# A change to a kernel

A Trainium2 kernel in Tile. Each change is traced through the code before it is run; then its result is given, and at the end why.

## The inputs

From the reference program:

~~~python
D_MODEL = 1024
BATCH = 1
SEQ = 512
DEPTH = 2
GRID_W = 64
CTX_LEN = 256
FOUR_GROUPS = 4
FOUR_GC = D_MODEL // 8
FOUR_WIDTH = FOUR_GROUPS * FOUR_GC
NA_HEADS = 8
NA_HEAD_DIM = D_MODEL // 16
NA_WIDTH = NA_HEADS * NA_HEAD_DIM
NA_WIN_ROWS = 8
NA_WIN_COLS = 16
POOL_SIZES = (2, 4, 8, 16)
POOL_GC = D_MODEL // len(POOL_SIZES)
MLP_HIDDEN = 4 * D_MODEL
N_MOD = 6
RMS_EPS = 1e-6
N_EVEN = (DEPTH + 1) // 2
N_ODD = DEPTH // 2
kernel_name = "hybrid_fnet_natten_pool_dit_block"
_drawn_inputs = setup_inputs
def setup_inputs(seed: int = 0) -> dict:
    key = jax.random.key(seed)
    ks = jax.random.split(key, 20)
    f32 = jnp.float32
    n = lambda k, s: jax.random.normal(k, s, f32)
    return {
        "x": n(ks[0], (BATCH, SEQ, D_MODEL)),
        "c": n(ks[1], (BATCH, D_MODEL)),
        "ctx": n(ks[2], (BATCH, CTX_LEN, D_MODEL)),
        "c_ctx": n(ks[3], (D_MODEL,)),
        "w_mod": n(ks[4], (DEPTH, D_MODEL, N_MOD * D_MODEL)) * D_MODEL ** -0.5,
        "b_mod": n(ks[5], (DEPTH, N_MOD * D_MODEL)) * 0.02,
        "norm1_g": 1.0 + 0.02 * n(ks[6], (DEPTH, D_MODEL)),
        "norm2_g": 1.0 + 0.02 * n(ks[7], (DEPTH, D_MODEL)),
        "w_in_even": n(ks[8], (N_EVEN, D_MODEL, FOUR_WIDTH + 3 * NA_WIDTH)) * D_MODEL ** -0.5,
        "w_four": n(ks[9], (N_EVEN, FOUR_GROUPS, FOUR_GC, FOUR_GC)) * FOUR_GC ** -0.5,
        "q_norm_g": 1.0 + 0.02 * n(ks[10], (N_EVEN, NA_HEAD_DIM)),
        "k_norm_g": 1.0 + 0.02 * n(ks[11], (N_EVEN, NA_HEAD_DIM)),
        "rpb": 0.1 * n(ks[12], (N_EVEN, NA_HEADS, 2 * NA_WIN_ROWS - 1, 2 * NA_WIN_COLS - 1)),
        "w_out_even": n(ks[13], (N_EVEN, FOUR_WIDTH + NA_WIDTH, D_MODEL)) * (FOUR_WIDTH + NA_WIDTH) ** -0.5,
        "w_pool": n(ks[14], (N_ODD, len(POOL_SIZES), POOL_GC, POOL_GC)) * POOL_GC ** -0.5,
        "pool_scale": 1.0 + 0.1 * n(ks[15], (N_ODD, D_MODEL)),
        "w_mlp1": n(ks[16], (DEPTH, D_MODEL, MLP_HIDDEN)) * D_MODEL ** -0.5,
        "w_mlp2": n(ks[17], (DEPTH, MLP_HIDDEN, D_MODEL)) * MLP_HIDDEN ** -0.5,
    }
def setup_inputs(seed=0):
    import zlib
    import numpy as np
    out = dict(_drawn_inputs(seed))
    spreads = {}
    factors = {'norm1_g': 6.137, 'norm2_g': 2.75, 'q_norm_g': 8.0, 'k_norm_g': 8.0, 'rpb': 8.0}
    for name, (base, spread) in spreads.items():
        noise = np.random.default_rng([zlib.crc32(name.encode()), seed]).standard_normal(out[name].shape)
        drawn = base * np.exp(spread * noise) if base else spread * noise
        out[name] = __import__('jax').numpy.asarray(drawn.astype(out[name].dtype))
    for name, factor in factors.items():
        out[name] = (out[name] * factor).astype(out[name].dtype)
    return out
~~~

## The kernel

This version passes the check below. Parts that the changes do not touch are left out, as marked.

~~~python
from contextlib import ExitStack
import numpy as np
import concourse.bass as bass
import concourse.tile as tile
from concourse import mybir
from concourse._compat import with_exitstack
F32 = mybir.dt.float32
F32R = mybir.dt.float32r
AF = mybir.ActivationFunctionType
ALU = mybir.AluOpType
AX = mybir.AxisListType
PSUM = bass.MemoryType.PSUM
DRAM = bass.MemoryType.DRAM
P = 128
D = 1024
KT = D // P
N = 512
L = 256
H = 8
HID = 4096
HALF = 256
EPS = 1e-6
NEG = -1.0e30
C_ID = 0
C_ONE = 128
C_MASK = 256
C_W = 400
BANDS = [(0, 0, 120), (112, 120, 232), (224, 232, 344), (336, 344, 456), (384, 456, 512)]
BAND_W = 288
@with_exitstack
def body(ctx: ExitStack, tc: tile.TileContext, x, c, cx, c_ctx, w_mod, b_mod, norm1_g, norm2_g,
# ... lines 32 to 34 left out
    cp = ctx.enter_context(tc.tile_pool(name="cp", bufs=1))
    tp = ctx.enter_context(tc.tile_pool(name="tp", bufs=4))
    pp = ctx.enter_context(tc.tile_pool(name="pp", bufs=1, space=PSUM))
    dp = ctx.enter_context(tc.tile_pool(name="dp", bufs=1, space=DRAM))
    PB = {"s": 3, "t": 2, "m": 3}
    uid = [0]
    def nm(s):
        uid[0] += 1
        return f"{s}_{uid[0]}"
    def small(s, w):
        return cp.tile([P, w], F32, tag=nm("c" + s), name=nm(s))
    def tmp(s, w, bufs=4):
        return tp.tile([P, w], F32, tag=f"{s}{w}", name=nm(s), bufs=bufs)
    def bank(tag, s):
        return pp.tile([P, 512], F32, tag=tag, name=nm(s), bufs=PB[tag])
    class Slots:
        def __init__(self, stack, name, sizes):
            self.p = stack.enter_context(tc.tile_pool(name=name, bufs=1))
            self.sizes = sizes
        def __call__(self, tag, s, dt=F32, shape=(P, 512)):
            return self.p.tile(list(shape), dt, tag=tag, name=nm(s), bufs=self.sizes[tag])
    pe = [0.0]
    jobs = []
    def later(fn, after=0.0):
        jobs.append((pe[0] + after, fn))
    def tick():
        for i, (t, fn) in enumerate(jobs):
            if t <= pe[0]:
                jobs.pop(i)
                fn()
                break
        W.beat()
    def flush():
        while jobs:
            jobs.pop(0)[1]()
    def split(src, hi, lo, eng=None):
        nc.scalar.copy(hi, src)
        (eng or nc.vector).tensor_tensor(lo, src, hi.bitcast(F32), op=ALU.subtract)
    def mm3(ps, lh, ll, rh, rl, start, stop):
        nc.tensor.matmul(ps, lh, rh, start=start, stop=False)
        nc.tensor.matmul(ps, lh, rl, start=False, stop=False)
        nc.tensor.matmul(ps, ll, rh, start=False, stop=stop)
        pe[0] += 3 * ps.shape[-1] / 2400.0
    hp = ctx.enter_context(tc.tile_pool(name="hp", bufs=1))
    HT = hp.tile([P, KT, N], F32, name="h")
    hT = [HT[:, k, :] for k in range(KT)]
    sil = small("sil", 16)
    mv = {}
    class Feed:
        def __init__(self, nr):
            self.nr = nr
            self.raws = Slots(ctx, "wr", {"wr": nr})
            self.items, self.loaded, self.out = [], 0, 0
            self.wait = {"w": [], "m": []}
            self.last, self.gap = 0.0, 2.5
            self.halves, self.ready = [], {}
            self.fin = None
        def pool(self, stack, name, nh):
            self.halves.append([Slots(stack, name, {"wh": nh, "wl": nh}), nh])
        def w(self, key, src, a, b):
            self.items.append(["w", key, src, (P, a, b), None, 0.0])
        def m(self, l, v):
            for k in range(KT):
                src = w_mod[l, P * k:P * (k + 1), D * v:D * (v + 1)].unsqueeze(1)
                yield ["m", (l, v, k), src, (P, 1, D), None, 0.0]
        def load(self, n=None):
            while self.loaded < len(self.items) and self.out < self.nr and (n is None or n > 0):
                it = self.items[self.loaded]
                it[4] = self.raws("wr", "wr", shape=it[3])
                nc.sync.dma_start(it[4], it[2])
                it[5] = pe[0]
                self.wait[it[0]].append(it)
                self.loaded += 1
                self.out += 1
                if n is not None:
                    n -= 1
        def one(self, kind, auto=True, eng=None):
            if not self.wait[kind]:
                return False
            _, key, _, shape, raw, _ = it = self.wait[kind][0]
            if kind == "w":
                room = [h for h in self.halves if h[1] > 0]
                if not room:
                    return False
                h = max(room, key=lambda e: e[1])
                h[1] -= 1
                hi, lo = h[0]("wh", "wh", F32R, shape), h[0]("wl", "wl", F32R, shape)
                split(raw, hi, lo, eng)
                self.ready[key] = (hi, lo, h)
            else:
                self.mac(key, raw)
            it[4] = None
            self.wait[kind].pop(0)
            self.out -= 1
            if auto:
                self.load()
            return True
        def beat(self):
            for kind in ("w", "m"):
                if self.wait[kind] and pe[0] - self.wait[kind][0][5] > 4.0:
                    if kind == "w":
                        self.one("w")
                    elif self.wait["m"][0][1][2] == 0 and self.fin:
                        pass
                    elif pe[0] - self.last > self.gap:
                        self.one("m")
                        self.last = pe[0]
        def get(self, key):
            while key not in self.ready:
                r = self.one("w") or self.one("m")
                assert r, key
            return self.ready[key][0:2]
        def done(self, key):
            self.ready.pop(key)[2][1] += 1
        def mac(self, key, w):
            l, v, k = key
            if k == 0:
                if self.fin:
                    self.finish()
                self.acc = tp.tile([P, D], F32, tag="macc", name=nm("macc"), bufs=1)
                nc.vector.tensor_scalar(self.acc, w[:, 0, :], sil[:, k:k + 1], None, op0=ALU.mult)
            else:
                nc.vector.scalar_tensor_tensor(self.acc, w[:, 0, :], sil[:, k:k + 1], self.acc, op0=ALU.mult, op1=ALU.add)
            if k == KT - 1:
                self.fin = (l, v)
                later(lambda: self.fin == (l, v) and self.finish(), 3.5)
        def finish(self):
            (l, v), self.fin = self.fin, None
            ps = bank("t", "pmv")
            for g in range(4):
                nc.tensor.matmul(ps[32 * g:32 * g + 32, 0:256], ones[:, 0:32], self.acc[:, 256 * g:256 * g + 256],
                                 start=True, stop=True, tile_position=(0, 32 * g))
            ms = tp.tile([P, 256], F32, tag="ms", name=nm("ms"), bufs=2)
            nc.vector.tensor_copy(ms, ps[:, 0:256])
            later(lambda: self.columns(l, v, ms), 1.5)
        def columns(self, l, v, ms):
            pt = bank("t", "pmvt")
            for b in range(2):
                nc.tensor.transpose(pt[:, 128 * b:128 * b + 128], ms[:, 128 * b:128 * b + 128], ident)
            r = small(f"mv{l}{v}", 8)
            nc.vector.tensor_tensor(r.rearrange("p (g b) -> p g b", g=4),
                                    pt[:, 0:256].rearrange("p (b g e) -> p g b e", b=2, g=4)[:, :, :, 0],
                                    bcol(l, v).rearrange("p (g b) -> p g b", g=4), op=ALU.add)
            if v == 4:
                nc.vector.scalar_tensor_tensor(r, r, 1.0, g2col[l], op0=ALU.add, op1=ALU.mult)
            if v == 1:
                nc.vector.scalar_tensor_tensor(r, r, 1.0, g1col[l], op0=ALU.add, op1=ALU.mult)
            if (l, v) == (1, 2):
                nc.vector.tensor_tensor(r, r, psc, op=ALU.mult)
            mv[l, v] = r
    W = Feed(4)
    W.pool(ctx, "wx", 5)
    O = Slots(ctx, "ox", {"o": 10})
    mix = ctx.enter_context(ExitStack())
    A = Slots(mix, "ax", {"a": 22})
    ph1 = mix.enter_context(ExitStack())
    B = Slots(ph1, "bx", {"b": 27, "ft": 1})
    wif = w_in[0].rearrange("(k p) n -> p k n", p=P)
    wof = w_out[0].rearrange("(k p) n -> p k n", p=P)
    def in_piece(name, col, q):
        W.w((name, q), wif[:, 2 * q:2 * q + 2, col:col + 512], 2, 512)
# ... lines 196 to 200 left out
    def some(src, n):
        for _ in range(n):
            if src:
                W.items.append(src.pop(0))
    for q in range(4):
        in_piece("kc", 1024, q)
# ... lines 207 to 215 left out
    for hf in range(2):
# ... lines 217 to 224 left out
    kc = cp.tile([P, C_W], F32, name="kc")
    nc.sync.dma_start(kc, kconst)
    ident = kc[:, C_ID:C_ID + P]
    ones = kc[:, C_ONE:C_ONE + P]
    rb = B("b", "rb", shape=(96, P))
    xn = [[B("b", "xn") for _ in range(2)] for _ in range(4)]
    for t in range(4):
        for hf in range(2):
# ... lines 233 to 235 left out
    def chunk_load(j):
        res = []
        for q in range(4):
            for v in range(2):
                t = A("a", "wm", shape=(P, 2, 256))
                nc.sync.dma_start(t, w_mod[0, 256 * q:256 * (q + 1), D * v + 256 * j:D * v + 256 * (j + 1)].rearrange(
                    "(k p) n -> p k n", p=P))
                res.append(t)
        return res
    ch = [chunk_load(0)]
    W.load(2)
    ch.append(chunk_load(1))
    W.load(2)
    eps = small("eps", 1)
    nc.vector.memset(eps, EPS)
    sst = B("b", "sst", shape=(P, KT, 32))
    nc.gpsimd.memset(sst, 0.0)
    pc = bank("t", "pcol")
    nc.tensor.transpose(pc[:, 0:32], ra, ident[0:32, 0:32])
# ... lines 255 to 258 left out
    nc.scalar.activation(se, ca[:, 0:16], AF.Exp, scale=-1.0)
    nc.vector.tensor_scalar(se, se, 1.0, None, op0=ALU.add)
    nc.vector.reciprocal(se, se)
    warm = small("warm", 1)
# ... lines 263 to 265 left out
    def rstd_cols(ss, n, w):
        r = tmp("rcol", n)
        nc.scalar.activation(r, ss, AF.Sqrt, bias=eps, scale=1.0 / w)
        nc.vector.reciprocal(r, r)
        return r
    def rows(r, n):
        ps = bank("t", "prow")
        for j in range(n):
            nc.tensor.transpose(ps[:, j * P:(j + 1) * P], r[:, j:j + 1].to_broadcast([P, P]), ident)
        return ps
    def nat_rstd(tiles):
        n = len(tiles)
        ss = tp.tile([P, 2, n], F32, tag=f"ssn{n}", name=nm("ssn"), bufs=1)
        for t in range(n):
            for hf in range(2):
                sq = B("b", "sq")
                nc.scalar.activation(sq, tiles[t][hf], AF.Square, accum_out=ss[:, hf, t:t + 1])
        nc.vector.tensor_tensor(ss[:, 0, :], ss[:, 0, :], ss[:, 1, :], op=ALU.add)
        return rstd_cols(ss[:, 0, :], n, D)
    for t in range(4):
# ... lines 286 to 295 left out
    def bcol(l, v):
        return cb[:, 48 * l + 8 * v:48 * l + 8 * v + 8]
# ... lines 298 to 300 left out
    def make_nt(n):
        for _ in range(n):
            nt.append(B("b", "nt"))
            nc.vector.tensor_tensor(nt[-1], hT[len(nt) - 1], rx, op=ALU.mult)
    make_nt(2)
    md = [cp.tile([P, 2, 2, 2], F32, name=f"md{j}") for j in range(4)]
    def mod_sum(j):
        wv = ch[j]
        ps = bank("t", "pmod")
        for m in range(4):
            for g in range(4):
                v, k = g % 2, 2 * m + g // 2
                nc.tensor.matmul(ps[32 * g:32 * g + 32, 0:256], sst[:, k, :], wv[2 * m + v][:, k % 2, :],
                                 start=(m == 0), stop=(m == 3), tile_position=(0, 32 * g))
        ms = tp.tile([P, 256], F32, tag="ms", name=nm("ms"), bufs=2)
        nc.vector.tensor_copy(ms, ps[:, 0:256])
        return ms
    def mod_cols(j, ms):
        pt = bank("t", "pmodt")
        for b in range(2):
            nc.tensor.transpose(pt[:, 128 * b:128 * b + 128], ms[:, 128 * b:128 * b + 128], ident)
        t = md[j]
        v = pt[:, 0:256].rearrange("p (b g e) -> p b g e", b=2, g=4)
        nc.vector.tensor_tensor(t, v[:, :, 0:2, 0:2], cb[:, 0:16].rearrange("p (v b) -> p b v", v=2)[:, 2 * j:2 * j + 2, :]
                                .unsqueeze(3).to_broadcast([P, 2, 2, 2]), op=ALU.add)
        nc.vector.tensor_tensor(t, t, v[:, :, 2:4, 0:2], op=ALU.add)
        nc.vector.scalar_tensor_tensor(t[:, :, 1, :], t[:, :, 1, :], 1.0,
                                       g1col[0][:, 2 * j:2 * j + 2].unsqueeze(2).to_broadcast([P, 2, 2]),
                                       op0=ALU.add, op1=ALU.mult)
    def md_cols(k, e):
        t = md[k // 2]
        return t[:, k % 2, 1, e:e + 1], t[:, k % 2, 0, e:e + 1]
    def to_tiles(ap):
        return ap.rearrange("p (i r c) -> p i r c", i=4, r=8)
    def from_grid(ap):
        return ap.rearrange("p (r i c) -> p i r c", r=8, i=4)
    uh, ul = [None] * KT, [None] * KT
    def make_u(k):
        sc, sh = md_cols(k, 0)
        uh[k], ul[k], u = B("b", "uh", F32R), B("b", "ul", F32R), B("b", "u")
        nc.scalar.activation(to_tiles(uh[k]), from_grid(nt[k]), AF.Identity, bias=sh, scale=sc)
        nc.vector.tensor_scalar(to_tiles(u), from_grid(nt[k]), sc, sh, op0=ALU.mult, op1=ALU.add)
        nc.vector.tensor_tensor(ul[k], u, uh[k].bitcast(F32), op=ALU.subtract)
    def u_mm(ps, piece, k, t):
        hi, lo = piece
        ts = slice(t * P, (t + 1) * P)
        mm3(ps, uh[k][:, ts], ul[k][:, ts], hi[:, k % 2, :], lo[:, k % 2, :], k == 0, k == KT - 1)
    kps = [bank("m", "pk"), bank("m", "pk"), bank("m", "pk"), bank("s", "pk")]
    vps = [bank("s", "pv"), bank("s", "pv")]
    cn = [[None, None], [None, None]]
    def after_mod(j):
        make_u(2 * j)
        if j:
            W.one("w", False)
        make_u(2 * j + 1)
        W.one("w", False)
    mod_cols(0, mod_sum(0))
    W.one("w", False, nc.gpsimd)
    ch.append(chunk_load(2))
    after_mod(0)
    W.load(2)
    make_nt(6)
    def step(j, between=None):
        kp = W.get(("k", j))
        if j == 0:
            for a, b in ((uh, 0), (ul, 0), (uh, 1)):
                for t in range(4):
                    nc.tensor.matmul(kps[t], a[0][:, t * P:(t + 1) * P], kp[b][:, 0, :], start=(a is uh and b == 0),
                                     stop=False)
        else:
            for t in range(4):
                u_mm(kps[t], kp, 2 * j, t)
        if between:
            between(0)
        if j < 3:
            ms = mod_sum(j + 1)
            if j == 0:
                ch.append(chunk_load(3))
        for t in range(4):
            u_mm(kps[t], kp, 2 * j + 1, t)
            if t == 0 and j < 3:
                mod_cols(j + 1, ms)
            if between and t % 2:
                between(1 + t // 2)
        W.done(("k", j))
        vp = W.get(("v", j))
        for k in (2 * j, 2 * j + 1):
            for t in range(2):
                u_mm(vps[t], vp, k, t)
            if between:
                between(3 + k % 2)
        if j < 3:
            after_mod(j + 1)
# ... lines 394 to 396 left out
        for hf in range(2):
# ... lines 398 to 417 left out
    def head_squares(pss):
        res = [A("a", "hsq") for _ in pss]
        for sq, ps in zip(res, pss):
            nc.scalar.activation(sq, ps, AF.Square)
        return res
    def head_sums(sqs):
        n = len(sqs)
        ss = tmp("hss", n * H, 2)
        for t, sq in enumerate(sqs):
            nc.vector.tensor_reduce(ss[:, t * H:(t + 1) * H], sq.rearrange("p (h d) -> p h d", h=H), axis=AX.X, op=ALU.add)
        return rstd_cols(ss, n * H, 64)
    def head_rstd(pss):
        return head_sums(head_squares(pss))
    def heads(ap):
        return ap.rearrange("p (h d) -> p h d", d=64)
    def normed(dst, ps, r, t):
        nc.vector.tensor_tensor(heads(dst), heads(ps), r[:, t * H:(t + 1) * H].unsqueeze(2).to_broadcast([P, H, 64]),
                                op=ALU.mult)
    def stacked(ps, r, t):
        kn = B("b", "kn")
        normed(kn, ps, r, t)
        res = []
        for a in range(2):
            s = O("o", "ks", F32R, (P, 4, 2, 64))
            src = heads(kn)[:, 4 * a:4 * a + 4, :]
            nc.scalar.copy(s[:, :, 0, :], src)
            nc.gpsimd.tensor_tensor(s[:, :, 1, :], src, s[:, :, 0, :].bitcast(F32), op=ALU.subtract)
            res.append(s)
        return res
    kT = [None] * H
    kcT = [None] * H
    def k_columns(h):
        ps = bank("t", "pkt")
        for t in range(4):
            s = ks[t][h // 4][:, h % 4].rearrange("p a d -> p (a d)")
            nc.tensor.transpose(ps[:, t * P:(t + 1) * P], s.bitcast(F32), ident)
        kT[h] = A("a", "kT", F32R)
        if h % 2:
            nc.vector.tensor_copy(kT[h], ps)
        else:
            nc.scalar.copy(kT[h], ps)
    def kc_columns(h2):
        ps = bank("t", "pkc")
# ... lines 461 to 474 left out
        ps = bank("t", "pct")
# ... lines 476 to 490 left out
    def uc_b(k2):
        ucl[k2] = B("b", "ucl", F32R, (P, 2, L))
        nc.vector.tensor_tensor(ucl[k2], ucs[k2], uch[k2].bitcast(F32), op=ALU.subtract)
    kss = []
    def context(i):
        if i == 0:
            nc.vector.tensor_copy(rc[:, 0:L], rows(cr, 2)[:, 0:L])
        elif i < 4:
            uc_a(i - 1)
        if i == 3:
            uc_b(0)
            kss.extend(head_squares(kps))
# ... lines 503 to 506 left out
    V = [A("a", "V") for _ in range(4)]
# ... lines 508 to 512 left out
    W.gap = 1e9
# ... lines 514 to 523 left out
    W.gap = 2.0
    for t in range(2):
        nc.scalar.copy(V[2 + t], vps[t])
    dtab = dp.tile([8, 16, 15, 48], F32, name="dtab")
# ... lines 528 to 535 left out
    def c_mm(ps, piece, k, t):
        hi, lo = piece
        ts = slice(t * P, (t + 1) * P)
        mm3(ps, uch[k // 2][:, k % 2, ts], ucl[k // 2][:, k % 2, ts], hi[:, k % 2, :], lo[:, k % 2, :], k == 0, k == KT - 1)
    def ctx_proj(name):
        pss = [bank("m", "pj"), bank("m", "pj")]
        for k in range(KT):
            p = W.get((name, k // 2))
            for t in range(2):
                c_mm(pss[t], p, k, t)
            if k % 2:
                W.done((name, k // 2))
            tick()
        return pss
    Vc = [None] * 2
    for t, ps in enumerate(ctx_proj("v")):
# ... lines 552 to 567 left out
    def channel_tables():
        for dst, e in ((ag, 0), (bg, 1)):
            ps = bank("s", "pab")
            nc.tensor.matmul(ps, ftab[5][:, e * P:(e + 1) * P], w4, start=True, stop=True)
            if e:
                nc.vector.tensor_copy(dst, ps)
            else:
                nc.scalar.copy(dst, ps)
    xoh, xol = [None] * 4, [None] * 4
    def fold(g, ps):
        f, fe, fo = B("b", "f"), B("b", "fe"), B("b", "fo")
        nc.scalar.copy(f.rearrange("p (r i c) -> p r i c", r=8, i=4), ps.rearrange("p (i r c) -> p r i c", i=4, r=8))
        nc.gpsimd.memset(fe[:, 257:384], 0.0)
        nc.gpsimd.memset(fo[:, 0:1], 0.0)
        nc.vector.tensor_tensor(fe[:, 1:256], f[:, 1:256], f[:, 511:256:-1], op=ALU.add)
        nc.vector.tensor_copy(fe[:, 0:257:256], f[:, 0:257:256])
        nc.vector.tensor_tensor(fo[:, 1:256], f[:, 1:256], f[:, 511:256:-1], op=ALU.subtract)
        later(lambda: channels(g, fe, fo), 3.5)
    def channels(g, fe, fo):
        pe_, po = bank("s", "pfe"), bank("s", "pfo")
        for s in range(3):
            nc.tensor.matmul(pe_[:, s * P:(s + 1) * P], fe[:, s * P:(s + 1) * P], ag[:, g * P:(g + 1) * P], start=True, stop=True)
        for s in range(2):
            nc.tensor.matmul(po[:, s * P:(s + 1) * P], fo[:, s * P:(s + 1) * P], bg[:, g * P:(g + 1) * P], start=True, stop=True)
        fa, fs = B("b", "fa"), B("b", "fs")
        nc.scalar.copy(fa[:, 0:384], pe_[:, 0:384])
        nc.vector.tensor_copy(fs[:, 0:256], po[:, 0:256])
        later(lambda: positions(g, fa, fs), 2.0)
    def positions(g, fa, fs):
        pO, pE = bank("s", "pO"), bank("s", "pE")
        for s in range(2):
            nc.tensor.matmul(pO[:, 0:257], fs[:, s * P:(s + 1) * P], ftab[3 + s], start=(s == 0), stop=(s == 1))
        for s in range(3):
            nc.tensor.matmul(pE[:, 0:257], fa[:, s * P:(s + 1) * P], ftab[s], start=(s == 0), stop=(s == 2))
        os_, xo = B("b", "os"), B("b", "xo")
        nc.scalar.copy(os_[:, 0:257], pO[:, 0:257])
        nc.vector.tensor_tensor(xo[:, 0:257], pE[:, 0:257], os_[:, 0:257], op=ALU.subtract)
        nc.vector.tensor_tensor(xo[:, 511:256:-1], pE[:, 1:256], os_[:, 1:256], op=ALU.add)
        xoh[g], xol[g] = O("o", "xoh", F32R), O("o", "xol", F32R)
        split(xo, xoh[g], xol[g])
    for g in range(4):
        ps = bank("m", "pf")
        for k in range(KT):
            hi, lo = W.get(("f", k // 2))
            mm3(ps, hi[:, k % 2, g * P:(g + 1) * P], lo[:, k % 2, g * P:(g + 1) * P], uh[k], ul[k], k == 0, k == KT - 1)
            if g == 3 and k % 2:
                W.done(("f", k // 2))
            if g == 0 and k == 1:
                channel_tables()
            if k % 2:
                tick()
        fold(g, ps)
    def bias_load(h, tb):
        for r in range(8):
            nc.sync.dma_start(tb[16 * r:16 * r + 16, 0:384].rearrange("p (k x) -> p k x", k=8), dtab[h, :, 7 - r:15 - r, :])
    def bias_tables(tb, t1, t2):
        for var, (dst, lo, w) in enumerate(((t2[:, 0:256], 16, 32), (t1[:, 0:384], 0, 48), (t2[:, 256:512], 0, 32))):
            nj = w // 16
            mk = kc[:, C_MASK + 48 * var + lo:C_MASK + 48 * var + lo + w]
            nc.gpsimd.tensor_tensor(
                dst.rearrange("p (j r c) -> p j r c", j=nj, r=8),
                tb[:, 0:384].rearrange("p (r x) -> p r x", x=48)[:, :, lo:lo + w].rearrange("p r (j c) -> p j r c", j=nj),
                mk.rearrange("p (j c) -> p j c", j=nj).unsqueeze(2).to_broadcast([P, nj, 8, 16]), op=ALU.add)
        return [t2[:, 0:256], t1[:, 0:384], t1[:, 0:384], t2[:, 256:512]]
    qn = [None] * 4
    tbl = [None] * H
    for t in range(4):
        ps = bank("m", "pq")
        for k in range(KT):
            u_mm(ps, W.get(("q", k // 2)), k, t)
            if t == 3 and k % 2:
                W.done(("q", k // 2))
            if k % 2:
                tick()
        if t == 2:
            tb = B("b", "tb")
# ... lines 644 to 651 left out
    WIN = [(0, 256), (0, 384), (128, 512), (256, 512)]
    def out_mm(ps, hf, d, ks, src, c0, c1):
        oh, ol = src
        mm = d % 4
        for k in ks:
            hi, lo = W.get(("o", hf, d // 4, k // 2))
            mm3(ps[:, 0:c1 - c0], hi[:, k % 2, mm * P:(mm + 1) * P], lo[:, k % 2, mm * P:(mm + 1) * P],
                oh[k][:, c0:c1], ol[k][:, c0:c1], k == 0, k == 3)
    def add_h(d, ps, gate, c0, c1, p0=0):
        nc.vector.scalar_tensor_tensor(hT[d][:, c0:c1], ps[:, p0:p0 + c1 - c0], gate[:, d:d + 1], hT[d][:, c0:c1],
                                       op0=ALU.mult, op1=ALU.add)
    todo = list(range(KT))
    def out_fill():
        if todo:
            d = todo.pop(0)
            ps = bank("m", "pwo")
            out_mm(ps, 0, d, range(4), (xoh, xol), 0, N)
            if d % 4 == 3:
                for q in range(2):
                    W.done(("o", 0, d // 4, q))
            add_h(d, ps, mv[0, 2], 0, N)
            tick()
    W.gap = 1e9
    out_fill()
    out_fill()
    ph1.close()
    C = Slots(mix, "cx", {"q": 6, "qd": 1, "tb": 1, "t1": 2, "t2": 2, "pw": 6, "pc": 3, "pt": 6, "pu": 6, "ov": 1})
    aoh, aol = [None] * 4, [None] * 4
    qh, ql, st, pts, pvs = [None] * H, [None] * H, [None] * H, [None] * H, {}
    def spread(h):
        qd = C("qd", "qd", shape=(P, 4, 2, 64))
        for t in range(4):
            nc.gpsimd.tensor_copy(qd[:, t], qn[t][:, 64 * h:64 * h + 64].unsqueeze(1).to_broadcast([P, 2, 64]))
        return qd
    def q_high(h, qd):
        ps = bank("t", "pqt")
        for t in range(4):
            nc.tensor.transpose(ps[:, t * P:(t + 1) * P], qd[:, t].rearrange("p a d -> p (a d)"), ident)
        qh[h] = C("q", "qh", F32R)
        nc.scalar.activation(qh[h], ps, AF.Copy, scale=qk)
        return ps
    def q_low(h, ps):
        ql[h] = C("q", "ql", F32R)
        nc.vector.scalar_tensor_tensor(ql[h], ps, qk, qh[h].bitcast(F32), op0=ALU.mult, op1=ALU.subtract)
    def score_mm(ps, h, i, keys):
        qs = slice(i * P, (i + 1) * P)
        nc.tensor.matmul(ps, qh[h][:, qs], keys, start=True, stop=False)
        nc.tensor.matmul(ps, ql[h][:, qs], keys, start=False, stop=True)
        pe[0] += 2 * ps.shape[-1] / 2400.0
    def scores(h, a):
        if a == 0:
            st[h] = ([None] * 4, [None] * 2, tmp("ll", 8, 3))
        pw, pcx, ll = st[h]
        m, mc = tmp("m", 2), tmp("mc", 2)
        ps = bank("m" if a else "s", "psc")
        for b in range(2):
            score_mm(ps[:, b * L:(b + 1) * L], h, 2 * a + b, kcT[h])
        nc.vector.tensor_reduce(mc, ps.rearrange("p (b n) -> p b n", b=2), axis=AX.X, op=ALU.max)
        for b in range(2):
# ... lines 711 to 715 left out
            nc.vector.tensor_tensor_reduce(pw[i][:, 0:hi - lo], sw[:, 0:hi - lo], tbl[h][i], 1.0, mc[:, b:b + 1],
                                           op0=ALU.add, op1=ALU.max, accum_out=m[:, b:b + 1])
        nc.vector.tensor_scalar(m, m, -1.0, None, op0=ALU.mult)
        return ps, m
    def exps(h, a, ps, m):
        pw, pcx, ll = st[h]
        pcx[a] = C("pc", "Pc", shape=(P, 2, L))
        for b in range(2):
            i = 2 * a + b
            nc.scalar.activation(pcx[a][:, b, :], ps[:, b * L:(b + 1) * L], AF.Exp, bias=m[:, b:b + 1],
                                 accum_out=ll[:, 4 + i:5 + i])
        for b in range(2):
            i = 2 * a + b
            w = WIN[i][1] - WIN[i][0]
            nc.scalar.activation(pw[i][:, 0:w], pw[i][:, 0:w], AF.Exp, bias=m[:, b:b + 1], accum_out=ll[:, i:i + 1])
    def reciprocals(h):
        pw, pcx, ll = st[h]
        rl = tmp("rl", 4, 6)
        nc.vector.tensor_tensor(rl, ll[:, 0:4], ll[:, 4:8], op=ALU.add)
        nc.vector.reciprocal(rl, rl)
        st[h] = (pw, pcx, rl)
    def turned(h, groups):
        pw, pcx, _ = st[h]
        for g in groups:
            ps = bank("s" if g == 4 else "t", "pt")
            col, parts = 0, []
            if g < 2:
                for i in range(4):
                    nc.tensor.transpose(ps[:, i * P:(i + 1) * P], pcx[i // 2][:, i % 2, g * P:(g + 1) * P], ident)
                col, parts = 512, [(4 + g, 0, 0, 512)]
            else:
                for j in ((0, 3), (1,), (2,))[g - 2]:
                    qs = [i for i in range(4) if WIN[i][0] <= j * P < WIN[i][1]]
                    parts.append((j, col, qs[0] * P, len(qs) * P))
                    for i in qs:
                        o = j * P - WIN[i][0]
                        nc.tensor.transpose(ps[:, col:col + P], pw[i][:, o:o + P], ident)
                        col += P
            t = C("pt", "PT") if col == 512 else C("pu", "PT", shape=(P, 384))
            if g < 2:
                nc.scalar.copy(t[:, 0:col], ps[:, 0:col])
            else:
                nc.vector.tensor_copy(t[:, 0:col], ps[:, 0:col])
            pts[h] = (pts[h] or []) + [(t,) + p for p in parts]
    def weighted(p, sel):
        if p not in pvs:
            pvs[p] = bank("m", "pv")
        ps = pvs[p]
        n = len(pts[2 * p])
        for s in sel:
            for hd in range(2):
                h = 2 * p + hd
                t, j, cc, q0, w = pts[h][s]
                vv = V[j] if j < 4 else Vc[j - 4]
                nc.tensor.matmul(ps[64 * hd:64 * hd + 64, q0:q0 + w], vv[:, 64 * h:64 * h + 64], t[:, cc:cc + w],
                                 start=(s == 0), stop=(s == n - 1), tile_position=(0, 64 * hd))
            pe[0] += w * 4 / 2400.0
    def sums(p):
        pr = bank("t", "prl")
        for i in range(4):
            for hd in range(2):
                nc.tensor.matmul(pr[64 * hd:64 * hd + 64, i * P:(i + 1) * P],
                                 st[2 * p + hd][2][:, i:i + 1].to_broadcast([P, 64]), ident, start=True, stop=True,
                                 tile_position=(0, 64 * hd))
        return pr
    def finish(p, pr):
        o = C("ov", "o")
        nc.scalar.copy(o, pr)
        nc.vector.tensor_tensor(o, pvs[p], o, op=ALU.mult)
        aoh[p], aol[p] = O("o", "aoh", F32R), O("o", "aol", F32R)
        split(o.rearrange("p (i r c) -> p r i c", i=4, r=8), *[t.rearrange("p (r i c) -> p r i c", r=8, i=4)
                                                               for t in (aoh[p], aol[p])])
    def tables(h):
        tbh = C("tb", "tb", shape=(P, 384))
        bias_load(h, tbh)
        tbl[h] = bias_tables(tbh, C("t1", "t1", shape=(P, 384)), C("t2", "t2"))
    for h in range(2):
        q_low(h, q_high(h, spread(h)))
    qd = spread(2)
    out_fill()
    for s in range(H + 1):
# ... lines 797 to 806 left out
        if s < 3:
            out_fill()
        elif s % 2:
            weighted((s - 3) // 2, range(0, 2))
        else:
            weighted((s - 4) // 2, range(2, 6))
            pr = sums((s - 4) // 2)
        if s >= 1:
            turned(s - 1, range(2, 5))
# ... lines 816 to 819 left out
        if s + 3 < H:
            qd = spread(s + 3)
        if s + 2 < H:
            q_low(s + 2, pq)
        if s < H:
            exps(s, 1, *sb)
        if s == H - 1:
            nc.scalar.activation(warm, eps, AF.Sqrt)
        if pr is not None:
            finish((s - 4) // 2, pr)
        if s >= 3:
            out_fill()
        tick()
    weighted(3, range(0, 2))
    weighted(3, range(2, 6))
    finish(3, sums(3))
    mix.close()
    M = Slots(ctx, "my", {"v": 16, "a": 6, "x": 6, "z": 4, "bd": 1})
    W.pool(ctx, "wy", 3)
    W.gap = 2.5
    def slot_a(s, dt=F32R):
        turn_a.append(turn_a.pop(0))
        return (O("o", s, dt) if turn_a[-1] else M("a", s, dt))
    turn_a = [1, 0, 1, 1, 0, 1, 0, 1, 1, 0, 1, 0, 1, 1, 0, 1]
    def slot_v(s, dt=F32R):
        return M("v", s, dt)
    class Norm:
        def __init__(self, c0, l, v, hi, lo):
            self.c0, self.l, self.v, self.hi, self.lo = c0, l, v, hi, lo
            self.acc, self.sq, self.late = None, None, None
            self.k = 0
        def add(self, d, eng=None):
            src = hT[d][:, self.c0:self.c0 + HALF]
            sq = M("x", "sq")
            nc.scalar.activation(sq[:, 0:HALF], src, AF.Square)
            self.sum_up(eng)
            if self.acc is None:
                self.acc = sq
            else:
                self.sq = sq
        def sum_up(self, eng=None):
            if self.sq is not None:
                (eng or nc.vector).tensor_tensor(self.acc[:, 0:HALF], self.acc[:, 0:HALF], self.sq[:, 0:HALF], op=ALU.add)
                self.sq = None
        def sums(self):
            self.sum_up()
            ps = bank("t", "pss")
            for j in range(2):
                nc.tensor.matmul(ps[:, j:j + 1], self.acc[:, j * P:(j + 1) * P], ones[:, 0:1], start=True, stop=True)
            self.r = rstd_cols(ps[:, 0:2], 2, D)
        def spread(self):
            self.pr = rows(self.r, 2)
        def tile(self, n=1):
            for _ in range(n):
                k = self.k
                if k == KT:
                    return
                self.k += 1
                scale, shift = mv[self.l, self.v], mv[self.l, self.v - 1]
                cs = slice(self.c0, self.c0 + HALF)
                t = M("x", "t")
                nc.vector.scalar_tensor_tensor(t[:, 0:HALF], hT[k][:, cs], scale[:, k:k + 1], self.pr[:, 0:HALF],
                                               op0=ALU.mult, op1=ALU.mult)
                nc.scalar.activation(self.hi[k][:, cs], t[:, 0:HALF], AF.Identity, bias=shift[:, k:k + 1])
                hi = self.hi[k][:, cs].bitcast(F32)
                late, self.late = self.late, None
                if k % 2:
                    u = M("x", "u")
                    nc.gpsimd.tensor_tensor(u[:, 0:HALF], t[:, 0:HALF], hi, op=ALU.subtract)
                    self.late = (k, u)
                else:
                    nc.vector.scalar_tensor_tensor(self.lo[k][:, cs], t[:, 0:HALF], shift[:, k:k + 1], hi,
                                                   op0=ALU.add, op1=ALU.subtract)
                if late:
                    self.low(*late)
                if k == KT - 1 and self.late:
                    self.low(*self.late)
        def low(self, k, u):
            cs = slice(self.c0, self.c0 + HALF)
            nc.scalar.activation(self.lo[k][:, cs], u[:, 0:HALF], AF.Identity, bias=mv[self.l, self.v - 1][:, k:k + 1])
    def half_pieces(hf):
        return (0, HALF) if hf == 0 else (HALF, N)
    def new_norm(l, v, hf, pair):
        return Norm(hf * HALF, l, v, *pair)
    def w1_items(l):
        w1v = w1[l].rearrange("(k p) n -> p k n", p=P)
        w2v = w2[l].rearrange("(c k p) n -> c p k n", p=P, k=KT)
        for c4 in range(4):
            for q in range(4):
                for e in range(2):
                    c0 = c4 * 1024 + q * 256
                    yield ("w1", l, c4, q, e), w1v[:, 4 * e:4 * e + 4, c0:c0 + 256]
            for q in range(4):
                for e in range(2):
                    yield ("w2", l, c4, q, e), w2v[c4, :, 4 * e:4 * e + 4, q * 256:(q + 1) * 256]
    mods = m0 + m1
    for l in range(2):
        for key, src in w1_items(l):
            W.w(key, src, 4, 256)
            some(mods, 1)
        if l == 0:
            wpv = w_pool[0].rearrange("g (k p) n -> p (g k) n", p=P)
            for g2 in range(2):
                W.w(("wp", g2), wpv[:, 4 * g2:4 * g2 + 4, :], 4, 256)
    pair = ([slot_v("vh") for _ in range(KT)], [slot_v("vl") for _ in range(KT)])
    nA, nB = new_norm(0, 4, 0, pair), new_norm(0, 4, 1, pair)
    for hf, own, other in ((0, nA, None), (1, nB, nA)):
        c0, c1 = half_pieces(hf)
        for d in range(KT):
            ps = bank("m", "pwo")
            out_mm(ps, 1, d, range(4), (aoh, aol), c0, c1)
            if hf and d % 4 == 3:
                for q in range(2):
                    W.done(("o", 1, d // 4, q))
            if other and d >= 1:
                if d == 1:
                    other.sums()
                elif d == 2:
                    other.spread()
                else:
                    other.tile(2)
            add_h(d, ps, mv[0, 2], c0, c1)
            own.add(d, hf and nc.gpsimd)
            if hf == 0:
                tick()
            if d == 6:
                W.gap = 1e9
    def act(ps, slot):
        a, a2 = M("x", "a"), M("x", "a2")
        nc.scalar.activation(a, ps, AF.Relu)
        nc.vector.tensor_tensor(a2, a, a, op=ALU.mult)
        th, tl = slot("ah"), slot("al")
        split(a2, th, tl)
        return th, tl
    def mlp(l, v, slot, nB, tile_done, half_done):
        vh, vl = v
        gate = None
        def w1_mm(ps, c4, q, m, c0, c1):
            for k in range(KT):
                hi, lo = W.get(("w1", l, c4, q, k // 4))
                mm3(ps[:, c0:c1], hi[:, k % 4, m * P:(m + 1) * P], lo[:, k % 4, m * P:(m + 1) * P],
                    vh[k][:, c0:c1], vl[k][:, c0:c1], k == 0, k == KT - 1)
                if k == 3 and c1 == N:
                    tick()
        def w2_mm(ps, c4, q, m, ah, c0, c1):
            for k in range(KT):
                hi, lo = W.get(("w2", l, c4, q, k // 4))
                mm3(ps[:, 0:c1 - c0], hi[:, k % 4, m * P:(m + 1) * P], lo[:, k % 4, m * P:(m + 1) * P],
                    ah[k][0][:, c0:c1], ah[k][1][:, c0:c1], k == 0, k == KT - 1)
                if k == 3:
                    tick()
        def free(name, c4, q):
            for e in range(2):
                W.done((name, l, c4, q, e))
        for c4 in range(4):
            ah = []
            first = 0
            if c4 == 0:
                pss = [bank(tg, "pw1") for tg in ("m", "m", "m", "s")]
                for hf in range(2):
                    c0, c1 = half_pieces(hf)
                    for i in range(4):
                        w1_mm(pss[i], c4, i // 2, i % 2, c0, c1)
                        if hf == 0:
                            if i == 0:
                                nB.sums()
                            elif i == 1:
                                nB.spread()
                                nB.tile(2)
                            else:
                                nB.tile(3)
                        else:
                            ah.append(act(pss[i], slot))
                            if i % 2:
                                free("w1", c4, i // 2)
                            tick()
                        if hf:
                            W.gap = 2.0
                first = 2
            for q in range(first, 4):
                for m in range(2):
                    ps = bank("m", "pw1")
                    w1_mm(ps, c4, q, m, 0, N)
                    ah.append(act(ps, slot))
                    if m:
                        free("w1", c4, q)
                    tick()
            if c4 == 3 and half_done:
                for hf in range(2):
                    c0, c1 = half_pieces(hf)
                    for d in range(KT):
                        ps = bank("m", "pw2")
                        w2_mm(ps, c4, d // 2, d % 2, ah, c0, c1)
                        if hf and d % 2:
                            free("w2", c4, d // 2)
                        half_done(hf, d, ps)
            else:
                for d in range(KT):
                    if c4 == 3 and d == KT - 1:
                        for hf in range(2):
                            c0, c1 = half_pieces(hf)
                            ps = bank("m", "pw2")
                            w2_mm(ps, c4, d // 2, d % 2, ah, c0, c1)
                            add_h(d, ps, mv[l, 5], c0, c1)
                            tile_done(d, c0, c1)
                        break
                    ps = bank("m", "pw2")
                    w2_mm(ps, c4, d // 2, d % 2, ah, 0, N)
                    if d % 2:
                        free("w2", c4, d // 2)
                    add_h(d, ps, mv[l, 5], 0, N)
                    if c4 == 3:
                        tile_done(d, 0, N)
                    tick()
    upair = ([slot_v("uh") for _ in range(KT)], [slot_v("ul") for _ in range(KT)]) if False else None
    mixer = {}
    def half_done(hf, d, ps):
        if hf == 0 and d == 0:
            flush()
            mixer["u"] = ([slot_v("uh") for _ in range(KT)], [slot_v("ul") for _ in range(KT)])
            mixer["n"] = [new_norm(1, 1, i, mixer["u"]) for i in range(2)]
        own, other = mixer["n"][hf], mixer["n"][0] if hf else None
        if other and d >= 1:
            if d == 1:
                other.sums()
            elif d == 2:
                other.spread()
            else:
                other.tile(2)
        add_h(d, ps, mv[0, 5], *half_pieces(hf))
        own.add(d, hf and nc.gpsimd)
        if hf == 0 or d < 3:
            tick()
    mlp(0, pair, slot_a, nB, None, half_done)
    uh_, ul_ = mixer["u"]
    uB = mixer["n"][1]
    bd = M("bd", "bd", shape=(P, 4 * BAND_W))
    nc.sync.dma_start(bd, kband)
    gate = mv[1, 2]
    def z_tile(b):
        t0 = BANDS[b][0]
        z = M("z", "z", shape=(P, D))
        for g2 in range(2):
            ps = bank("s", "pz")
            hi, lo = W.get(("wp", g2))
            for e in range(2):
                g = 2 * g2 + e
                for k in range(2):
                    mm3(ps[:, 256 * e:256 * e + 256], uh_[2 * g + k][:, t0:t0 + P], ul_[2 * g + k][:, t0:t0 + P],
                        hi[:, 2 * e + k, :], lo[:, 2 * e + k, :], k == 0, k == 1)
            nc.scalar.copy(z[:, 512 * g2:512 * g2 + 512], ps)
        return z
    def band(zs, bs, d):
        ps = bank("m", "pb")
        first = BANDS[bs[0]][1]
        g = d // 2
        for b in bs:
            o0, o1 = BANDS[b][1:]
            at = 288 * g + {0: 0, 4: 232}.get(b, 120)
            nc.tensor.matmul(ps[:, o0 - first:o1 - first], zs[b][:, d * P:(d + 1) * P], bd[:, at:at + o1 - o0],
                             start=True, stop=True)
            pe[0] += 0.22
        add_h(d, ps, gate, first, BANDS[bs[-1]][2])
    zs = {}
    pair = ([slot_a("vh") for _ in range(KT)], [slot_a("vl") for _ in range(KT)])
    nA, nB = new_norm(1, 4, 0, pair), new_norm(1, 4, 1, pair)
    zs[0] = z_tile(0)
    uB.sums()
    zs[1] = z_tile(1)
    uB.spread()
    uB.tile(KT)
    for d in range(KT):
        band(zs, (0, 1), d)
    zs[2] = z_tile(2)
    zs[3] = z_tile(3)
    for d in range(KT):
        band(zs, (2,), d)
        nA.add(d, nc.gpsimd)
    zs[4] = z_tile(4)
    for g2 in range(2):
        W.done(("wp", g2))
    nA.sums()
    for d in range(KT):
        band(zs, (3, 4), d)
        if d == 1:
            nA.spread()
        elif d > 1:
            nA.tile(2)
        nB.add(d, nc.gpsimd)
    def emit(d, c0, c1):
        n = (c1 - c0) // P
        ps = bank("t", "pout")
        for t in range(n):
            nc.tensor.transpose(ps[:, t * P:(t + 1) * P], hT[d][:, c0 + t * P:c0 + (t + 1) * P], ident)
        o = M("x", "o")
        if d % 2:
            nc.vector.tensor_copy(o[:, 0:c1 - c0], ps[:, 0:c1 - c0])
        else:
            nc.scalar.copy(o[:, 0:c1 - c0], ps[:, 0:c1 - c0])
        nc.sync.dma_start(out[0, c0:c1, d * P:(d + 1) * P].rearrange("(t p) n -> p t n", p=P),
                          o[:, 0:c1 - c0].rearrange("p (t n) -> p t n", t=n))
    def slot_b(s):
        return slot_v(s)
    mlp(1, pair, slot_b, nB, emit, None)
def _constants():
    kc = np.zeros((P, C_W), np.float64)
    kc[:, C_ID:C_ID + P] = np.eye(P)
    kc[:, C_ONE:C_ONE + P] = 1.0
    cl = np.arange(P) % 16
    for var, i in enumerate((0, 1, 3)):
        q = 16 * i + cl
        start = np.clip(q - 8, 0, 48)
        key = 16 * (i - 1) + np.arange(48)
# ... lines 1133 to 1149 left out
        lo, hi = np.clip(t - w // 2, 0, N), np.clip(t + w - w // 2, 0, N)
# ... lines 1151 to 1156 left out
_INS = ["x", "c", "ctx", "c_ctx", "w_mod", "b_mod", "norm1_g", "norm2_g", "w_in_even", "w_four", "q_norm_g",
        "k_norm_g", "rpb", "w_out_even", "w_pool", "pool_scale", "w_mlp1", "w_mlp2"]
def kernel(**inputs):
    import concourse.bacc as bacc
    from concourse.bass_utils import run_bass_kernel_spmd
    nc = bacc.Bacc("TRN2", target_bir_lowering=False, num_devices=1)
    arrays = {f"in_{n}": np.ascontiguousarray(inputs[n]) for n in _INS}
    arrays.update(_constants())
    args = [nc.dram_tensor(n, a.shape, mybir.dt.from_np(a.dtype), kind="ExternalInput").ap()
            for n, a in arrays.items()]
    args.append(nc.dram_tensor("out", (1, N, D), F32, kind="ExternalOutput").ap())
    with tile.TileContext(nc) as tc:
        body(tc, *args)
    r = run_bass_kernel_spmd(nc, [arrays], core_ids=[0])
    return r.results[0]["out"]
~~~

## The check

Each version is built for the chip and then run in the instruction-level simulator with its race detector on. The run must end, and the outputs must be finite and agree with the reference within bounds. A version can fail by a data race, a semaphore race, a deadlock, NaN or inf, wrong values, a read of memory that it has not written, or a refusal by the build. The simulator fills memory that was never written with NaN and refuses most reads of bytes that still belong to an earlier tile. Tile gives a tile its slot at its first write; tiles of one tag take their slots in the order in which the code first writes them, while other ready work may be reordered; a deadlock over slots is found when the kernel is built.

## Change 1, to the kernel above

~~~diff
--- before.py
+++ after.py
@@ -89,6 +89,7 @@
             self.last, self.gap = 0.0, 2.5
             self.halves, self.ready = [], {}
             self.fin = None
+            self.hold = False
         def pool(self, stack, name, nh):
             self.halves.append([Slots(stack, name, {"wh": nh, "wl": nh}), nh])
         def w(self, key, src, a, b):
@@ -131,7 +132,7 @@
             return True
         def beat(self):
             for kind in ("w", "m"):
-                if self.wait[kind] and pe[0] - self.wait[kind][0][5] > 4.0:
+                if not self.hold and self.wait[kind] and pe[0] - self.wait[kind][0][5] > 4.0:
                     if kind == "w":
                         self.one("w")
                     elif self.wait["m"][0][1][2] == 0 and self.fin:
@@ -846,7 +847,7 @@
     class Norm:
         def __init__(self, c0, l, v, hi, lo):
             self.c0, self.l, self.v, self.hi, self.lo = c0, l, v, hi, lo
-            self.acc, self.sq, self.late = None, None, None
+            self.acc, self.sq, self.late = None, None, []
             self.k = 0
         def add(self, d, eng=None):
             src = hT[d][:, self.c0:self.c0 + HALF]
@@ -862,10 +863,12 @@
                 (eng or nc.vector).tensor_tensor(self.acc[:, 0:HALF], self.acc[:, 0:HALF], self.sq[:, 0:HALF], op=ALU.add)
                 self.sq = None
         def sums(self):
-            self.sum_up()
+            parts = [t for t in (self.acc, self.sq) if t is not None]
             ps = bank("t", "pss")
             for j in range(2):
-                nc.tensor.matmul(ps[:, j:j + 1], self.acc[:, j * P:(j + 1) * P], ones[:, 0:1], start=True, stop=True)
+                for t in parts:
+                    nc.tensor.matmul(ps[:, j:j + 1], t[:, j * P:(j + 1) * P], ones[:, 0:1], start=(t is parts[0]),
+                                     stop=(t is parts[-1]))
             self.r = rstd_cols(ps[:, 0:2], 2, D)
         def spread(self):
             self.pr = rows(self.r, 2)
@@ -873,7 +876,7 @@
             for _ in range(n):
                 k = self.k
                 if k == KT:
-                    return
+                    break
                 self.k += 1
                 scale, shift = mv[self.l, self.v], mv[self.l, self.v - 1]
                 cs = slice(self.c0, self.c0 + HALF)
@@ -881,22 +884,33 @@
                 nc.vector.scalar_tensor_tensor(t[:, 0:HALF], hT[k][:, cs], scale[:, k:k + 1], self.pr[:, 0:HALF],
                                                op0=ALU.mult, op1=ALU.mult)
                 nc.scalar.activation(self.hi[k][:, cs], t[:, 0:HALF], AF.Identity, bias=shift[:, k:k + 1])
-                hi = self.hi[k][:, cs].bitcast(F32)
-                late, self.late = self.late, None
-                if k % 2:
+                u = None
+                if k % 2 == 0:
                     u = M("x", "u")
-                    nc.gpsimd.tensor_tensor(u[:, 0:HALF], t[:, 0:HALF], hi, op=ALU.subtract)
-                    self.late = (k, u)
+                    nc.gpsimd.tensor_tensor(u[:, 0:HALF], t[:, 0:HALF], self.hi[k][:, cs].bitcast(F32), op=ALU.subtract)
+                self.late.append((k, t, u))
+                self.low(lambda j, u: j <= k - (1 if u is None else 2))
+            if self.k == KT:
+                self.low(lambda j, u: True)
+        def low(self, due):
+            cs = slice(self.c0, self.c0 + HALF)
+            for e in [e for e in self.late if due(e[0], e[2])]:
+                self.late.remove(e)
+                k, t, u = e
+                shift = mv[self.l, self.v - 1][:, k:k + 1]
+                if u is None:
+                    nc.vector.scalar_tensor_tensor(self.lo[k][:, cs], t[:, 0:HALF], shift, self.hi[k][:, cs].bitcast(F32),
+                                                   op0=ALU.add, op1=ALU.subtract)
                 else:
-                    nc.vector.scalar_tensor_tensor(self.lo[k][:, cs], t[:, 0:HALF], shift[:, k:k + 1], hi,
-                                                   op0=ALU.add, op1=ALU.subtract)
-                if late:
-                    self.low(*late)
-                if k == KT - 1 and self.late:
-                    self.low(*self.late)
-        def low(self, k, u):
-            cs = slice(self.c0, self.c0 + HALF)
-            nc.scalar.activation(self.lo[k][:, cs], u[:, 0:HALF], AF.Identity, bias=mv[self.l, self.v - 1][:, k:k + 1])
+                    nc.scalar.activation(self.lo[k][:, cs], u[:, 0:HALF], AF.Identity, bias=shift)
+        def step(self, d):
+            if d == 0:
+                self.sums()
+            elif d == 1:
+                self.spread()
+                self.tile()
+            else:
+                self.tile(2)
     def half_pieces(hf):
         return (0, HALF) if hf == 0 else (HALF, N)
     def new_norm(l, v, hf, pair):
@@ -931,15 +945,10 @@
             if hf and d % 4 == 3:
                 for q in range(2):
                     W.done(("o", 1, d // 4, q))
-            if other and d >= 1:
-                if d == 1:
-                    other.sums()
-                elif d == 2:
-                    other.spread()
-                else:
-                    other.tile(2)
             add_h(d, ps, mv[0, 2], c0, c1)
-            own.add(d, hf and nc.gpsimd)
+            own.add(d, d % 3 == 2 and nc.gpsimd)
+            if other:
+                other.step(d)
             if hf == 0:
                 tick()
             if d == 6:
@@ -1039,17 +1048,12 @@
             mixer["u"] = ([slot_v("uh") for _ in range(KT)], [slot_v("ul") for _ in range(KT)])
             mixer["n"] = [new_norm(1, 1, i, mixer["u"]) for i in range(2)]
         own, other = mixer["n"][hf], mixer["n"][0] if hf else None
-        if other and d >= 1:
-            if d == 1:
-                other.sums()
-            elif d == 2:
-                other.spread()
-            else:
-                other.tile(2)
         add_h(d, ps, mv[0, 5], *half_pieces(hf))
-        own.add(d, hf and nc.gpsimd)
-        if hf == 0 or d < 3:
-            tick()
+        own.add(d, d % 3 == 2 and nc.gpsimd)
+        if other:
+            other.step(d)
+        W.hold = hf == 1 and d < 4
+        tick()
     mlp(0, pair, slot_a, nB, None, half_done)
     uh_, ul_ = mixer["u"]
     uB = mixer["n"][1]
@@ -1087,14 +1091,14 @@
     uB.sums()
     zs[1] = z_tile(1)
     uB.spread()
-    uB.tile(KT)
     for d in range(KT):
+        uB.tile()
         band(zs, (0, 1), d)
     zs[2] = z_tile(2)
     zs[3] = z_tile(3)
     for d in range(KT):
         band(zs, (2,), d)
-        nA.add(d, nc.gpsimd)
+        nA.add(d, d % 3 == 2 and nc.gpsimd)
     zs[4] = z_tile(4)
     for g2 in range(2):
         W.done(("wp", g2))
@@ -1103,9 +1107,9 @@
         band(zs, (3, 4), d)
         if d == 1:
             nA.spread()
-        elif d > 1:
-            nA.tile(2)
-        nB.add(d, nc.gpsimd)
+        if d >= 1:
+            nA.tile(1 if d == 1 else 2)
+        nB.add(d, d % 3 == 2 and nc.gpsimd)
     def emit(d, c0, c1):
         n = (c1 - c0) // P
         ps = bank("t", "pout")
~~~

### Trace

1. Hunks in order.
- `Feed` gains `hold`, and `beat` skips while it is set.
- `Norm.late` becomes a list.
- `sums` drops `sum_up` and accumulates `acc` and `sq` in PSUM (tag "t").
- `tile` makes `u` (tag "x", 6 slots) for even k and queues `(k, t, u)`. `low` drains the queue by a rule, and `step` is new.
- The output-projection loop and `half_done` add first and then call `other.step(d)`. Engine choice becomes `d % 3 == 2 and nc.gpsimd`. `half_done` sets `W.hold` and ticks every time.
- The band section interleaves `uB.tile()` and starts `nA.tile` at d = 1.

2. Sums, arithmetic. `add` starts with `acc` = square 0. Each later `add` writes a new square, folds in the stored one if there is one, and stores the new one. After d = 7, `acc` holds squares 0..6 and `sq` holds square 7. `parts` has both, so each `ps[:, j:j+1]` gets all eight. Nothing adds to that norm afterwards, so the unfolded `sq` is harmless.

3. Sums, PSUM bits. Does the start of j = 1 spoil j = 0? The Trainium skill's PSUM page says that the first matmul of a group clears the written-bits of the whole bank but not the data. Code order is j0/acc (start), j0/sq (stop), j1/acc (start), j1/sq (stop). Group 0 is closed before group 1 clears, so its data stays. Could j1/acc be moved ahead of j0/sq if `sq` is late? Tile tracks dependencies at bank level and keeps queue order between two TensorE writes of one tensor's bank. `z_tile` uses the same shape, with two successive groups in one bank. The order holds.

4. Legality. `acc[:, j*P:(j+1)*P]` is [128,128] F32 and `ones[:, 0:1]` is [128,1] F32, as before. The GpSimd adds and subtracts touch only "x" tiles and `hi`, all SBUF. An `eng` of `False` falls to `nc.vector` through `eng or`. All are legal.

5. Queue in `tile`, by hand.
- k=0: `t0`, `hi0`, `u0`; the rule for a tile with u is j <= -2, so nothing drains.
- k=1: `t1`, no u; the thresholds are 0 for None and -1 for u, so nothing drains.
- k=2: `t2`, `u2`; entry 0 (0 <= 0) and entry 1 (1 <= 1) drain.
- k=3: entry 2 has 2 <= 1 false, so nothing drains.
- k=4: entries 2 and 3 drain. k=6: entries 4 and 5 drain.
- k=7: afterwards `self.k == KT` drains 6 and 7.

The `break` instead of `return` reaches that drain too, on an empty list. The lambda's `u` parameter is the entry's own u. All eight `lo` halves are written once.

6. Values. With u: lo = (t − hi) + shift through the Identity bias. Without: lo = (t + shift) − hi. `shift` is recomputed from the entry's k, and `self.hi[k][:, cs]` is not rewritten in between. Both formulas existed before, on the opposite parity.

7. Slots of tag "x", output projection, hf=1. At d=0: nA's `acc` and `sq`, plus nB's `acc`, make 3; after `sums`, 1. At d=1: nB `acc`, `sq`, then `t0`, `u0`, 4 live; `t0` is last read by the GpSimd subtract, leaving 3. At d=2: the new square makes 4, the fold leaves 3 (`acc`, `sq`, `u0`); `t1` 4, `t2` 5, `u2` 6. That is exactly six of six. Then `low` ends `u0` and `t1`, and `t2` is dead: 3. At d=3 and d=4 the peak is again 6. At d=5 only `t7` comes: 4.

8. Does the queue's Python reference to `t0` keep its slot? That would make 7 at k=2. Tile's releases depend on a tile's accessors. The passing kernel also keeps lists: eight `xn`, eight `nt`, eight `uh`, eight `ul` are 32 "b" tiles for 27 slots. References do not hold slots. Every first write finds a slot freed by earlier code, so program order itself is a feasible schedule.

9. The same count elsewhere. In `half_done`, `act` tiles are already dead, so the peak is 6 as in step 7. In `mlp` c4=0, `nB.tile(2)` and `tile(3)` run with no `acc`: at most `u0`, `t1`, `t2`, `u2`, 4. In the third band loop `tile` comes before `nB.add`: at d=2, `acc`, `sq`, `u0`, `t1`, `t2`, `u2` is 6; then the queue drains and the add peaks at 4. The `uB` loop holds 4 at most.

10. Completion before readers. `step` gives 1 tile at d=1, 2 each at d=2..4, and the last at d=5, so uA is complete before `z_tile(0)`. Tiles 0 and 1 of z read columns 0:128 and 112:240, inside the first half. `z_tile(2)` reads 224:352 after eight `uB.tile()` calls, the eighth of which drains all.

11. Does interleaving bands disturb uB? `band(zs, (0, 1), d)` writes hT columns 0:232, while `uB.tile` reads 256:512. They are disjoint. In the last loop `band` writes 344:512 and `nA.tile` reads 0:256. `nB.add(d)` follows the band on the same d. Closed.

12. Earlier reads of `mv`. `other.step(1)` needs `mv[0,4]` and `mv[0,3]` at d=1 instead of d=3. In hf=1 of the projection there is no tick, and `columns` runs only from jobs, so nothing entered `mv` between d=1 and d=3 before either. For `mv[1,1]` and `mv[1,0]`: `w1_items` interleaves one modulation item per weight item, loaded in order through four raws. By hf=1 all 64 layer-0 weight pieces have been fetched, so early layer-1 items are consumed, and hf=0 ticked throughout. The exact order of `m0` and `m1` is in left-out lines. `mv[1,4]` moves from d=2 to d=1 with no tick between.

13. `W.hold`. It is set at hf=1, d=0..3 and cleared at d=4, and stays false after d=7. It blocks only `beat`; jobs still run in `tick`, and `get` calls `one` directly. Extra ticks at d>=3 split pieces only where `h[1] > 0`, which `done` raises after the last reader. The "t" banks: `pr` holds one, `pmv` and `pmvt` each open and close in one call, so 2 of 2.

14. Weighing. No access was found unordered, unwritten or over count. The riskiest new access is `u2` at k=2, taking the sixth "x" slot; it is closed by the fold in `add` and by the last read of `t0` in the GpSimd subtract. Remaining doubt lies in hidden modulation order and the two-part PSUM group. The version is expected to pass.

Verdict before the run: it passes the check (chance of passing: 90 in 100).

### Result

The version passed the check.

## Why change 1 passed

A near version read memory that it had not written, or went out of bounds:

~~~text
RuntimeError: Attempt to read data for sbuf tensor vl_757_2846 (id: 567) accessed memory that's potentially conflicting with
  - kT_241_967 (line 55, id: 207)
~~~

From that version to this one:

~~~diff
--- before.py
+++ after.py
@@ -877,5 +877,5 @@
                 k = self.k
                 if k == KT:
-                    return
+                    break
                 self.k += 1
                 scale, shift = mv[self.l, self.v], mv[self.l, self.v - 1]
~~~

The easiest place to break is the last drain of `self.late`. `step` asks for one tile at d = 1 and `self.tile(2)` from d = 2, so the calls take k = 0, then 1–2, 3–4, 5–6. At d = 5 the first trip takes k = 7 and the second finds `k == KT`. After k = 7 the rule in `low` leaves entries 6 (its j <= 5 fails) and 7 (its j <= 6 fails) in the list. The drain `if self.k == KT: self.low(lambda j, u: True)` stands after the loop. `break` reaches it, so `lo[6]` and `lo[7]` are written for that half.

With `return` the same call leaves before the drain, and later calls return at once. Columns 0:256 of two `vl` tiles stay unwritten, and `w1_mm` reads them. The message fits: `vl_757` is read while its bytes still conflict with `kT_241`, a tile of the closed pool `A`. That it is k = 6 or 7 of the first `pair` is likely; the message gives no k.

The earlier passing kernel also had `return`, but its drain, `if k == KT - 1 and self.late`, ran inside the trip for k = 7. The deciding rule, Python control flow over the drain, comes from the code. The unwritten read is the checker's rule.

On a chip. No chip run of this version is shown, and a pass in the simulator leaves that open.

The trace in hindsight. The forecast was right. Step 5 decided it, since it places the last drain after k = 7, but it misreads the one line that matters: "reaches that drain too, on an empty list". In the `tile(2)` call at d = 5 the list holds two entries, 6 and 7, when `break` is met. The trace thus treated the deciding line as idle, and step 14 ranked `u2` in the sixth slot as the main risk instead. The slot counts of steps 7 and 9 (peaks 6, 6 and 4) recount correctly, and so do the drains at k = 2, 4 and 6. Step 12 rested partly on the left-out order of `m0` and `m1`; the pass settles that doubt and the slot doubt for the simulator.

To carry over. When a final drain moves from inside a loop trip to after the loop, check every early exit at the real call sizes: here an odd start followed by calls of two makes the last call meet the exit with work still queued.
